# A change to a kernel

A Trainium2 kernel in Tile. Each change is traced through the code before it is run; then its result is given, and at the end why.

## The inputs

From the reference program:

~~~python
D_MODEL = 1024
BATCH = 1
SEQ = 1024
DEPTH = 1
CHUNK = 64
D_MIX = D_MODEL
HEAD_DIM = 64
SGU_WIDTH = D_MIX // 4
SGU_HEADS = SGU_WIDTH // HEAD_DIM
SGU_BLOCK = 128
S5_WIDTH = D_MIX // 4
S5_GROUP = 16
S5_N_GROUPS = S5_WIDTH // S5_GROUP
S5_STATE = 64
S5_DT_MIN = 0.001
S5_DT_MAX = 0.1
ATTN_WIDTH = D_MIX // 2
ATTN_HEADS = ATTN_WIDTH // HEAD_DIM
BAND_CHUNKS = 9
BAND = BAND_CHUNKS * CHUNK
MAX_REL = 256
IN_COLS = 2 * SGU_WIDTH + S5_WIDTH + 3 * ATTN_WIDTH
OUT_NORM_GROUP = 64
N_EXPERT_GROUPS = 4
EXPERTS_PER_GROUP = 4
N_EXPERTS = N_EXPERT_GROUPS * EXPERTS_PER_GROUP
TOP_K = 2
D_EXPERT = D_MODEL // 4
EPS = 1e-6
NEG_INF = -1e30
kernel_name = "hybrid_chunk_causal_parallel_heads_hmoe"
~~~

The reference program's inputs, by name, type and shape:

~~~text
x: float32 [1, 1024, 1024]
norm_mix: float32 [1, 1024]
w_in: float32 [1, 1024, 2304]
sgu_norm: float32 [1, 256]
sgu_w: float32 [1, 4, 128, 128]
sgu_b: float32 [1, 4, 128]
s5_lambda_re: float32 [1, 16, 64]
s5_lambda_im: float32 [1, 16, 64]
s5_log_dt: float32 [1, 16]
s5_b_re: float32 [1, 16, 64, 16]
s5_b_im: float32 [1, 16, 64, 16]
s5_c_re: float32 [1, 16, 16, 64]
s5_c_im: float32 [1, 16, 16, 64]
s5_d: float32 [1, 256]
s5_glu_w: float32 [1, 256, 256]
s5_glu_b: float32 [1, 256]
q_norm: float32 [1, 64]
k_norm: float32 [1, 64]
rel_bias: float32 [1, 8, 513]
out_norm: float32 [1, 1024]
w_out: float32 [1, 1024, 1024]
norm_ffn: float32 [1, 1024]
router_group_w: float32 [1, 1024, 4]
router_group_b: float32 [1, 4]
router_expert_w: float32 [1, 4, 1024, 4]
router_expert_b: float32 [1, 4, 4]
w_gate: float32 [1, 16, 1024, 256]
w_up: float32 [1, 16, 1024, 256]
w_down: float32 [1, 16, 256, 1024]
~~~

## The kernel

This version passes the check below. Parts that the changes do not touch are left out, as marked.

~~~python
import concourse.bass as bass
import concourse.tile as tile
from concourse import mybir
F32 = mybir.dt.float32
F32R = mybir.dt.float32r
BF = mybir.dt.bfloat16
I32 = mybir.dt.int32
AF = mybir.ActivationFunctionType
OP = mybir.AluOpType
AX = mybir.AxisListType
PSUM = bass.MemoryType.PSUM
DRAM = bass.MemoryType.DRAM
S = 1024
D = 1024
KD = 8
NT = 8
NH = 8
NG = 16
NE = 16
EPS = 1e-6
BIG = 1e30
MAGIC_I = 1597463007.0
RND = 12582912.0
SLOTS = 32
FARS = 9
FAR = {"z5_0", "z5_1", "kt", "vt", "y", "hg", "w1t", "w1", "cs", "cst", "zz", "f5", "w2", "tp5", "yT", "sg5", "sq5", "gluw", "x2", "h2", "rwd"}
def trunk(tc, A, dbg=None, upto="all"):
    nc = tc.nc
    pe, dve, act, pool, sp = nc.tensor, nc.vector, nc.scalar, nc.gpsimd, nc.sync
    stack = []
    def enter(cm):
        stack.append(cm)
        return cm.__enter__()
    consts = enter(tc.tile_pool(name="consts", bufs=1))
    slots = enter(tc.tile_pool(name="slots", bufs=1))
    raws = enter(tc.tile_pool(name="raws", bufs=4))
    small = enter(tc.tile_pool(name="small", bufs=4))
    work = enter(tc.tile_pool(name="work", bufs=2))
    dram = enter(tc.tile_pool(name="dram", bufs=1, space=DRAM))
    psum_cm = tc.tile_pool(name="psum", bufs=1, space=PSUM)
    psum = enter(psum_cm)
    def const(name, shape, dt=F32):
        return consts.tile(shape, dt, name=name)
    def slot(name, shape, dt=F32):
        return slots.tile(shape, dt, name=name, tag="far" if name in FAR else "slot", bufs=FARS if name in FAR else SLOTS)
    def raw(name, shape):
        return raws.tile(shape, F32, name=name, tag="raw")
    def big(name, shape, dt=F32):
        return psum.tile(shape, dt, name=name, tag="big", bufs=3)
    def acc(name, shape, dt=F32):
        return psum.tile(shape, dt, name=name, tag="acc", bufs=2)
    def bc(ap, shape):
        return ap.to_broadcast(shape)
    def dump(name, view):
        if dbg is not None and name in dbg:
            sp.dma_start(dbg[name], view)
    side = []
    def tick(n=1):
        while n and side:
            try:
                next(side[0])
                n -= 1
            except StopIteration:
                side.pop(0)
    def f32(ap):
        return ap.bitcast(F32)
    def rsqrt(out, ss, n, mean):
        p = out.shape[0]
        h = small.tile([128, 16], F32, name="rq_h", tag="rq_h")
        a = small.tile([128, 16], F32, name="rq_a", tag="rq_a")
        y = small.tile([128, 16], F32, name="rq_y", tag="rq_y")
        h, a, y = h[:p, :n], a[:p, :n], y[:p, :n]
        dve.tensor_scalar(h, ss, mean, EPS, op0=OP.mult, op1=OP.add)
        dve.tensor_scalar(y.bitcast(I32), h.bitcast(I32), -0.5, MAGIC_I, op0=OP.mult, op1=OP.add)
        for it in range(3):
            dve.scalar_tensor_tensor(a, y, -0.5, h, op0=OP.mult, op1=OP.mult)
            dve.tensor_tensor(a, a, y, op=OP.mult)
            dve.scalar_tensor_tensor(out if it == 2 else y, a, 1.5, y, op0=OP.add, op1=OP.mult)
    def split(hi, lo, src, eng_lo=None):
        act.activation(hi, src, AF.Copy)
        (eng_lo or dve).tensor_tensor(lo, src, f32(hi), op=OP.subtract)
    def mm3(out, ah, al, bh, bl, first, last):
        pe.matmul(out, ah, bh, start=first, stop=False)
        pe.matmul(out, ah, bl, start=False, stop=False)
        pe.matmul(out, al, bh, start=False, stop=last)
    x = A["x"].rearrange("b s d -> (b s) d")
    xt = {}
    def load_x(tb):
        t = slot("xt", [128, D])
        sp.dma_start(t, x[tb * 128:(tb + 1) * 128, :])
        return t
    iot = const("iot", [128, 128], I32)
    pool.iota(iot, pattern=[[1, 128]], base=0, channel_multiplier=-1)
    ident = const("ident", [128, 128])
    dve.tensor_scalar(ident, iot, 0.0, None, op0=OP.is_equal)
    def junk():
        return work.tile([128, D], BF, name="junk", tag="w2")
    def bcast_row(name, src, n):
        t = slot(name, [128, n])
        act.dma_start(t, bass.AP(tensor=src.tensor, offset=src.offset, ap=[[0, 128], [1, n]]))
        return t
    gmix = bcast_row("gmix", A["norm_mix"], D)
    hT = [slot(f"hTh{k}", [128, S], F32R) for k in range(KD)]
    lT = [slot(f"hTl{k}", [128, S], F32R) for k in range(KD)]
    w_in = A["w_in"]
    def load_w(c0, n):
        his, los = [], []
        per = 1024 // n
        for r in range(KD // per):
            rw = raw("rw", [128, per, n])
            sp.dma_start(rw, w_in[r * per * 128:(r + 1) * per * 128, c0:c0 + n]
                         .rearrange("(k p) c -> p k c", p=128))
            h = slot("wh", [128, per, n], F32R)
            l = slot("wl", [128, per, n], F32R)
            split(h, l, rw)
            his += [h[:, i] for i in range(per)]
            los += [l[:, i] for i in range(per)]
        return his, los
    def proj(out, sel, w):
        his, los = w
        for k in range(KD):
            mm3(out, hT[k][:, sel], lT[k][:, sel], his[k], los[k], k == 0, k == KD - 1)
    gz = []
    def sgu_proj(tb):
        a = acc("pj", [128, 512])
        proj(a, slice(tb * 128, (tb + 1) * 128), W["sgu"])
        if tb % 2 == 0:
            gz.append(slot("gz", [128, 2, 512]))
        act.activation(gz[tb // 2][:, tb % 2], a, AF.Gelu_apprx_tanh)
    W = {}
    for pr in range(4):
        xs = [load_x(2 * pr), load_x(2 * pr + 1)]
        ss = small.tile([128, 2], F32, name="ssx")
        rs = small.tile([128, 2], F32, name="rsx")
        for q in range(2):
            act.activation(junk(), xs[q], AF.Square, accum_out=ss[:, q:q + 1])
        rsqrt(rs, ss, 2, 1.0 / D)
        xn = []
        for q in range(2):
            t = slot("xn", [128, D])
            dve.scalar_tensor_tensor(t, xs[q], rs[:, q:q + 1], gmix, op0=OP.mult, op1=OP.mult)
            xn.append(t)
        for kq in range(2):
            p = big("hTp", [128, 4, 256])
            for q in range(2):
                for k in range(4):
                    kk = 4 * kq + k
                    pe.transpose(p[:, k, q * 128:(q + 1) * 128], xn[q][:, kk * 128:(kk + 1) * 128], ident)
            for k in range(4):
                kk = 4 * kq + k
                sl = slice(pr * 256, (pr + 1) * 256)
                split(hT[kk][:, sl], lT[kk][:, sl], p[:, k])
        if pr == 0:
            W["sgu"] = load_w(0, 512)
        sgu_proj(2 * pr)
        sgu_proj(2 * pr + 1)
    gsgu = bcast_row("gsgu", A["sgu_norm"], 256)
    sgb = const("sgb", [128, 4])
    act.dma_start(sgb, A["sgu_bT"])
    wsr = slot("wsr", [128, 2, 4, 128])
    act.dma_start(wsr[:, 0], A["sgu_wT"])
    pool.memset(wsr[64:128, 0, :, 0:64], 0.0)
    wsh = slot("wsh", [128, 2, 4, 128], F32R)
    split(wsh[:, 0], wsh[:, 1], wsr[:, 0])
    oa = []
    def sgu():
        for tq in range(2):
            gq_ = gz[2 * tq:2 * tq + 2]
            sv = small.tile([128, 4], F32, name="sv")
            rv = small.tile([128, 4], F32, name="rv")
            vn = slot("vn", [128, 4, 256])
            vh = slot("vh", [128, 4, 256], F32R)
            vl = slot("vl", [128, 4, 256], F32R)
            for t in range(4):
                g = gq_[t // 2][:, t % 2, 256:512]
                dve.tensor_tensor_reduce(out=vn[:, t], in0=g, in1=g, scale=1.0, scalar=0.0, op0=OP.mult, op1=OP.add,
                                         accum_out=sv[:, t:t + 1])
            rsqrt(rv, sv, 4, 1.0 / 256)
            for t in range(4):
                dve.scalar_tensor_tensor(vn[:, t], gq_[t // 2][:, t % 2, 256:512], rv[:, t:t + 1], gsgu,
                                         op0=OP.mult, op1=OP.mult)
            split(vh, vl, vn)
            yield
            p = big("sgup", [128, 4, 4, 64])
            for h in range(4):
                hs = slice(h * 64, (h + 1) * 64)
                mm3(p[:, h], wsh[:, 0, h], wsh[:, 1, h], vh[:, :, hs], vl[:, :, hs], True, True)
            o = slot("oa", [128, 4, 256])
            for h in range(4):
                hs = slice(h * 64, (h + 1) * 64)
                for t in range(2):
                    dve.scalar_tensor_tensor(o[:, 2 * t:2 * t + 2, hs], p[:, h, 2 * t:2 * t + 2], sgb[:, h:h + 1],
                                             gq_[t][:, :, hs], op0=OP.add, op1=OP.mult)
            yield
            if dbg is not None and "o_a" in dbg:
                sp.dma_start(dbg["o_a"].rearrange("(t p) c -> p t c", p=128)[:, 4 * tq:4 * tq + 4], o)
            sq = slot("sqa", [128, 16, 64])
            of = o.rearrange("p t (g c) -> p (t g) c", c=64)
            act.activation(sq, of, AF.Square)
            so = small.tile([128, 16], F32, name="so")
            ro = small.tile([128, 16], F32, name="ro")
            dve.tensor_reduce(so, sq, axis=AX.X, op=OP.add)
            rsqrt(ro, so, 16, 1.0 / 64)
            dve.tensor_tensor(of, of, bc(ro[:, :, None], [128, 16, 64]), op=OP.mult)
            oa.append(o)
            yield
    side.append(sgu())
    W["s5"] = load_w(512, 256)
    z5 = [slot(f"z5_{i}", [128, 8, 8, 16]) for i in range(2)]
    for j in range(8):
        a = acc("pj", [128, 256])
        proj(a, slice(j, S, 8), W["s5"])
        for i in range(2):
            act.activation(z5[i][:, :, 7 - j, :], a[:, i * 128:(i + 1) * 128].rearrange("p (g h) -> p g h", g=8), AF.Copy)
        tick()
    carve = {"t": slot("s5c", [128, 1024]), "o": 0}
    def tmp(shape, p=128):
        n = 1
        for q in shape[1:]:
            n *= q
        o = carve["o"]
        carve["o"] = o + n
        assert o + n <= 1024
        v = carve["t"][0:p, o:o + n]
        if len(shape) == 3:
            v = v.rearrange("p (a b) -> p a b", a=shape[1])
        if len(shape) == 4:
            v = v.rearrange("p (a b c) -> p a b c", a=shape[1], b=shape[2])
        return v
    lam = const("lam", [128, 2, NG])
    act.dma_start(lam, A["lam2"])
    ldt = const("ldt", [128, NG])
    act.dma_start(ldt, bass.AP(tensor=A["log_dt"].tensor, offset=A["log_dt"].offset, ap=[[0, 128], [1, NG]]))
    bc_in = slot("bc_in", [128, 4, NG, 16])
    act.dma_start(bc_in, A["bc2"])
    d5 = const("d5", [16, NG])
    act.dma_start(d5, A["s5_dT"])
    dt = const("dt5", [128, NG])
    act.activation(dt, ldt, AF.Exp)
    th = const("th5", [128, NG])
    dve.tensor_tensor(th, lam[:, 1], dt, op=OP.mult)
    lr = const("lr5", [128, NG])
    dve.tensor_tensor(lr, lam[:, 0], dt, op=OP.mult)
    I2PI_H = 0.159149169921875
    I2PI_L = 0.15915494309189535 - I2PI_H
# ... lines 246 to 264 left out
    SC = 6.283185
    def angles(eng, cs, mul, g0, ng, n, t1, t2):
        sh = [128, ng, n]
        m = bc(mul[:, None, :], sh)
# ... lines 269 to 278 left out
        act.activation(cs, cs, AF.Sin, scale=SC)
# ... lines 280 to 320 left out
    dve.tensor_scalar(nsgn, sgn, -1.0, None, op0=OP.mult)
    bcm = slot("bcm", [128, 4, NG, 16])
    bx, by = bc_in[:, 0], bc_in[:, 1]
    sh = [128, NG, 16]
    kr_b, ki_b = bc(kap[:, 0, :, None], sh), bc(kap[:, 1, :, None], sh)
    kt = tmp([128, NG, 16])
    kis = const("kis", [128, 1, NG])
    dve.tensor_scalar(kis[:, 0], kap[:, 1], sgn, None, op0=OP.mult)
    dve.tensor_tensor(bcm[:, 0], kr_b, bx, op=OP.mult)
    dve.tensor_tensor(kt, bc(kis[:, 0, :, None], sh), by, op=OP.mult)
    dve.tensor_tensor(bcm[:, 0], bcm[:, 0], kt, op=OP.add)
    dve.tensor_tensor(bcm[:, 1], kr_b, by, op=OP.mult)
    dve.tensor_scalar(bcm[:, 1], bcm[:, 1], sgn, None, op0=OP.mult)
    dve.tensor_tensor(kt, ki_b, bx, op=OP.mult)
    dve.tensor_tensor(bcm[:, 1], bcm[:, 1], kt, op=OP.subtract)
    dve.tensor_scalar(bcm[:, 2], bc_in[:, 2], nsgn, None, op0=OP.mult)
    dve.tensor_scalar(bcm[:, 3], bc_in[:, 3], -1.0, None, op0=OP.mult)
    P1, P2, P3, P4 = (bcm[:, i] for i in range(4))
    lagd = dram.tile([NG, 16, 15 * 16], F32, name="lagd")
    carve["t"], carve["o"] = slot("s5d", [128, 1024]), 0
    lags = tmp([128, NG, 16])
    zer = tmp([128, 2, 112])
    dve.memset(zer, 0.0)
    lt = lagd[:]
    sp.dma_start(bass.AP(tensor=lt.tensor, offset=lt.offset, ap=[[480, 128], [240, 2], [1, 112]]), zer)
    dg = tmp([16, NG, 16], 16)
    dve.tensor_tensor(dg, bc(d5[:, :, None], [16, NG, 16]), bc(ident[0:16, None, 0:16], [16, NG, 16]), op=OP.mult)
    glub = const("glub", [128, 256])
    act.dma_start(glub, bass.AP(tensor=A["glu_b"].tensor, offset=A["glu_b"].offset, ap=[[0, 128], [1, 256]]))
    y5 = [slot(f"y5_{i}", [128, 8, 128]) for i in range(2)]
    u5 = [slot(f"u5_{i}", [128, 8, 128]) for i in range(2)]
    def s5():
        for h in range(2):
            p = big("s5u", [128, 8, 128])
            for g in range(8):
                pe.transpose(p[:, g, :], z5[h][:, g].rearrange("p j h -> p (j h)"), ident)
            act.activation(u5[h], p, AF.Copy)
        yield
        sh = [128, 4, 8, 16]
        for b in range(4):
            g0 = 4 * b
            t = slot("w1t", [128, 2, 4, 8, 16])
            dve.tensor_tensor(t[:, 0], bc(akr[:, g0:g0 + 4, 0:8, None], sh), bc(P1[:, g0:g0 + 4, None, :], sh), op=OP.mult)
            pool.tensor_tensor(t[:, 1], bc(aki[:, g0:g0 + 4, 0:8, None], sh), bc(P2[:, g0:g0 + 4, None, :], sh), op=OP.mult)
            dve.tensor_tensor(t[:, 0], t[:, 0], t[:, 1], op=OP.add)
            p = big("s5a", [128, 2, 4, 128])
            for g in range(4):
                wg = t[:, 0, g].rearrange("p k h -> p (k h)")
                pe.matmul(p[:, 0, g, 0:16], wg, P3[:, g0 + g, :], start=True, stop=True)
                pe.transpose(p[:, 1, g, :], wg, ident)
            act.activation(lags[:, g0:g0 + 4, :], p[:, 0, :, 0:16], AF.Copy)
            w = slot("w1", [128, 2, 4, 128])
            act.activation(w[:, 0], p[:, 1], AF.Copy)
            act.activation(w[:, 1, :, 0:64], p[:, 1, :, 64:128], AF.Copy)
            act.activation(w[:, 1, :, 64:128], p[:, 1, :, 0:64], AF.Copy, scale=-1.0)
            dve.tensor_tensor(lags[0:16, g0:g0 + 4], lags[0:16, g0:g0 + 4], dg[:, g0:g0 + 4], op=OP.add)
            for l in range(8):
                sp.dma_start(bass.AP(tensor=lt.tensor, offset=lt.offset + g0 * 3840 + (7 + l) * 16,
                                     ap=[[240, 16], [3840, 4], [1, 16]]), lags[16 * l:16 * l + 16, g0:g0 + 4])
            yield
# ... lines 381 to 400 left out
            for g in range(4):
                dve.tensor_tensor_scan(zz[:, 1, g, :], bc(rad[:, g0 + g:g0 + g + 1], [128, 128]), zz[:, 0, g, :], 0.0,
                                       op0=OP.mult, op1=OP.add)
            f = slot("f5", [128, 2, 4, 128])
            pool.memset(f[:, :, :, 0:1], 0.0)
            for q in range(2):
                (dve if q else pool).tensor_tensor(f[:, q, :, 1:], cs[:, q, :, 0:127], zz[:, 1, :, 0:127], op=OP.mult)
            yield
            w2 = slot("w2", [128, 2, 4, 8, 16])
            ar, ai = bc(akr[:, g0:g0 + 4, 1:9, None], sh), bc(aki[:, g0:g0 + 4, 1:9, None], sh)
            p3, p4 = bc(P3[:, g0:g0 + 4, None, :], sh), bc(P4[:, g0:g0 + 4, None, :], sh)
            dve.tensor_tensor(w2[:, 0], ar, p3, op=OP.mult)
            pool.tensor_tensor(w2[:, 1], ai, p4, op=OP.mult)
            dve.tensor_tensor(w2[:, 0], w2[:, 0], w2[:, 1], op=OP.add)
            dve.tensor_copy(w2[0:64, 1], w2[64:128, 0])
            dve.tensor_scalar(w2[64:128, 1], w2[0:64, 0], -1.0, None, op0=OP.mult)
            tp = slot("tp5", [128, 4, 128])
            for jr in range(8):
                sp.dma_start(tp[16 * jr:16 * jr + 16], bass.AP(tensor=lt.tensor, offset=lt.offset + g0 * 3840 + jr * 16,
                                                               ap=[[240, 16], [3840, 4], [1, 128]]))
            yield
            py = big("s5y", [128, 4, 8, 16])
            for g in range(4):
                o = py[:, g].rearrange("p i h -> p (i h)")
                for q in range(2):
                    pe.matmul(o, f[:, q, g, :], w2[:, q, g].rearrange("p i h -> p (i h)"), start=(q == 0), stop=False)
                pe.matmul(o, u5[b // 2][:, (g0 + g) % 8, :], tp[:, g, :], start=False, stop=True)
            yo = y5[b // 2][:, :, (b % 2) * 64:(b % 2) * 64 + 64].rearrange("p i (g h) -> p g i h", g=4)
            act.activation(yo, py, AF.Gelu_apprx_tanh)
            yield
        gluw = slot("gluw", [128, 2, 256])
        act.dma_start(gluw, A["glu_w"].rearrange("(k p) n -> p k n", p=128))
        for iq in range(2):
            p = big("yTp", [128, 4, 2, 128])
            for i in range(4):
                for h in range(2):
                    pe.transpose(p[:, i, h, :], y5[h][:, 4 * iq + i, :], ident)
            yT = slot("yT", [128, 4, 2, 128])
            act.activation(yT, p, AF.Copy)
            yield
            a = big("glu", [128, 4, 256])
            for i in range(4):
                for h in range(2):
                    pe.matmul(a[:, i, :], yT[:, i, h, :], gluw[:, h, :], start=(h == 0), stop=(h == 1))
            sg = slot("sg5", [128, 4, 256])
            dve.tensor_tensor(sg, a, bc(glub[:, None, :], [128, 4, 256]), op=OP.add)
            act.activation(sg, sg, AF.Sigmoid)
            for h in range(2):
                pool.tensor_tensor(y5[h][:, 4 * iq:4 * iq + 4, :], y5[h][:, 4 * iq:4 * iq + 4, :],
                                   sg[:, :, h * 128:(h + 1) * 128], op=OP.mult)
            yield
        if dbg is not None and "o_b" in dbg:
            for h in range(2):
                sp.dma_start(dbg["o_b"].rearrange("(c i) n -> c i n", i=8)[:, :, h * 128:(h + 1) * 128], y5[h])
        for h in range(2):
            sq = slot("sq5", [128, 8, 2, 64])
            yv = y5[h].rearrange("p i (g c) -> p i g c", g=2)
            act.activation(sq, yv, AF.Square)
            s5s = small.tile([128, 8, 2], F32, name="s5s")
            r5s = small.tile([128, 8, 2], F32, name="r5s")
            dve.tensor_reduce(s5s, sq, axis=AX.X, op=OP.add)
            rsqrt(r5s.rearrange("p a b -> p (a b)"), s5s.rearrange("p a b -> p (a b)"), 16, 1.0 / 64)
            pool.tensor_tensor(yv, yv, bc(r5s[:, :, :, None], [128, 8, 2, 64]), op=OP.mult)
            yield
    side.append(s5())
    def qk_proj(name, w):
        out = []
        for tb in range(NT):
            a = acc("pj", [128, 512])
            proj(a, slice(tb * 128, (tb + 1) * 128), w)
            if tb % 2 == 0:
                out.append(slot(name, [128, 2, 512]))
                s16 = small.tile([128, 2, 8], F32, name="s16")
                r16 = small.tile([128, 2, 8], F32, name="r16")
            act.activation(out[-1][:, tb % 2], a, AF.Copy)
            sq = work.tile([128, 512], F32, name="sqk", tag="w2")
            act.activation(sq, a, AF.Square)
            dve.tensor_reduce(s16[:, tb % 2], sq.rearrange("p (h c) -> p h c", c=64), axis=AX.X, op=OP.add)
            if tb % 2 == 1:
                rsqrt(r16.rearrange("p a b -> p (a b)"), s16.rearrange("p a b -> p (a b)"), 16, 1.0 / 64)
                ov = out[-1].rearrange("p t (h c) -> p t h c", c=64)
                dve.tensor_tensor(ov, ov, bc(r16[:, :, :, None], [128, 2, 8, 64]), op=OP.mult)
            tick(3 if name == "kt" else 1)
        return out
    W["k"] = load_w(1280, 512)
    kt_ = qk_proj("kt", W["k"])
    W["q"] = load_w(768, 512)
    qt_ = qk_proj("qt", W["q"])
    W["v"] = load_w(1792, 512)
    vt = []
    for tb in range(NT):
        a = acc("pj", [128, 512])
        proj(a, slice(tb * 128, (tb + 1) * 128), W["v"])
        if tb % 2 == 0:
            vt.append(slot("vt", [128, 2, 512]))
        act.activation(vt[-1][:, tb % 2], a, AF.Copy)
        tick()
    tick(100)
    gqk = const("gqk", [128, 2])
    act.dma_start(gqk, A["qk2"])
    gq = const("gq", [128, 1])
    dve.tensor_scalar(gq, gqk[:, 0:1], -(64 ** -0.5), None, op0=OP.mult)
    gk = gqk[:, 1:2]
    bd = dram.tile([NH, 128, 767], F32, name="bd")
    bv = bd[:]
    rb = A["relx"]
    sp.dma_start(bv, bass.AP(tensor=rb.tensor, offset=rb.offset, ap=[[767, NH], [0, 128], [1, 767]]))
    nbias = []
    for h in range(NH):
        t = slot("nbias", [128, 640])
        sp.dma_start(t, bass.AP(tensor=bv.tensor, offset=bv.offset + h * 128 * 767 + 127, ap=[[766, 128], [1, 640]]))
        pool.tensor_scalar(t, t, -1.0, None, op0=OP.mult)
        pool.memset(t[0:64, 576:640], BIG)
        pool.memset(t[64:128, 0:64], BIG)
        nbias.append(t)
    kh, kl, q2s, oc = {}, {}, {}, []
    def q_T(i):
        pq = acc("pq", [128, 4, 128])
        for p_ in range(4):
            pe.transpose(pq[:, p_], qt_[i // 2][:, i % 2, p_ * 128:(p_ + 1) * 128], ident)
        q2 = slot("q2", [128, 8, 128], F32R)
        for r in range(2):
            rows, other = slice(64 * r, 64 * r + 64), slice(64 - 64 * r, 128 - 64 * r)
            act.activation(q2[rows, r:8:2], pq[rows], AF.Copy, scale=gq[rows])
            dve.scalar_tensor_tensor(q2[other, r:8:2], pq[rows], gq[rows], f32(q2[rows, r:8:2]),
                                     op0=OP.mult, op1=OP.subtract)
        q2s[i] = q2
    def k_T(i):
        pk = acc("pk", [128, 4, 128])
        for p_ in range(4):
            pe.transpose(pk[:, p_], kt_[i // 2][:, i % 2, p_ * 128:(p_ + 1) * 128], ident)
        kp, ks = i // 2, slice((i % 2) * 128, (i % 2) * 128 + 128)
        if i % 2 == 0:
            for hq in range(2):
                kh[hq, kp] = slot("kh", [128, 4, 256], F32R)
            kl[kp] = slot("kl", [128, 4, 256], F32R)
        for r in range(2):
            rows, other = slice(64 * r, 64 * r + 64), slice(64 - 64 * r, 128 - 64 * r)
            for hq in range(2):
                src = pk[rows, 2 * hq:2 * hq + 2]
# ... lines 541 to 545 left out
    def scores(i, h):
# ... lines 547 to 560 left out
        mn = small.tile([128, 1], F32, name="mn")
# ... lines 562 to 566 left out
    def weighted(i, h, st, ps):
# ... lines 568 to 582 left out
        if h4 == 3:
            oT = work.tile([64, 4, 128], F32, name="ocT", tag="w2")
            act.activation(oT, po, AF.Copy)
            p2 = acc("po2", [128, 4, 64])
            for q in range(4):
                pe.transpose(p2[:, q], oT[:, q], ident[0:64, 0:64])
            rl = small.tile([128, 4], F32, name="rl")
            dve.reciprocal(rl, ols[i][:, 4 * hh:4 * hh + 4])
            dve.tensor_tensor(oc[i // 2][:, i % 2, hh * 256:hh * 256 + 256].rearrange("p (h c) -> p h c", c=64), p2,
                              bc(rl[:, :, None], [128, 4, 64]), op=OP.mult)
    q_T(0)
    k_T(0)
    pend = []
    for i in range(NT):
        if i % 2 == 0:
            oc.append(slot("oc", [128, 2, 512]))
        ols[i] = small.tile([128, 8], F32, name="ol")
        for h in range(NH):
            pend.append((i, h) + scores(i, h))
            if len(pend) > 2:
                weighted(*pend.pop(0))
            if i + 1 < NT and h in (1, 4):
                (q_T if h == 1 else k_T)(i + 1)
    while pend:
        weighted(*pend.pop(0))
    if dbg is not None and "o_c" in dbg:
        for q in range(4):
            sp.dma_start(dbg["o_c"].rearrange("(t p) c -> p t c", p=128)[:, 2 * q:2 * q + 2], oc[q])
    gffn = bcast_row("gffn", A["norm_ffn"], D)
    gout = const("gout", [128, 2, KD])
    act.dma_start(gout, A["gT"])
    wr = slot("wr", [128, KD, 20])
    act.dma_start(wr, A["w_router"].rearrange("(k p) n -> p k n", p=128))
    dve.tensor_tensor(wr, wr, bc(gout[:, 1, :, None], [128, KD, 20]), op=OP.mult)
    br = const("br", [128, 20])
    act.dma_start(br, bass.AP(tensor=A["b_router"].tensor, offset=A["b_router"].offset, ap=[[0, 128], [1, 20]]))
    woh, wol = [], []
    for k in range(KD):
        rw = raw("rwo", [128, D])
        sp.dma_start(rw, A["w_out"][k * 128:(k + 1) * 128, :])
        h = slot("woh", [128, D], F32R)
        l = slot("wol", [128, D], F32R)
        act.activation(h, rw, AF.Copy, scale=gout[:, 0, k:k + 1])
        dve.scalar_tensor_tensor(l, rw, gout[:, 0, k:k + 1], f32(h), op0=OP.mult, op1=OP.subtract)
        woh.append(h)
        wol.append(l)
    oTb = []
    for h in range(2):
        p = big("oTbp", [128, 8, 128])
        for i in range(8):
            pe.transpose(p[:, i, :], y5[h][:, i, :], ident)
        oh = slot(f"oTbh{h}", [128, S], F32R)
        ol = slot(f"oTbl{h}", [128, S], F32R)
        split(oh.rearrange("p (c i) -> p i c", i=8), ol.rearrange("p (c i) -> p i c", i=8), p)
        oTb.append((oh, ol))
    out = A["out"]
    h2d = dram.tile([S, D], F32, name="h2d")
    lg = const("lg", [128, NT, 20])
    def o_pre(tb):
        oct_ = oc[tb // 2][:, tb % 2]
        sq = work.tile([128, 512], F32, name="sqc", tag="w2")
        act.activation(sq, oct_, AF.Square)
        s8 = small.tile([128, 8], F32, name="s8")
        r8 = small.tile([128, 8], F32, name="r8")
        dve.tensor_reduce(s8, sq.rearrange("p (h c) -> p h c", c=64), axis=AX.X, op=OP.add)
        rsqrt(r8, s8, 8, 1.0 / 64)
        ov = oct_.rearrange("p (h c) -> p h c", c=64)
        dve.tensor_tensor(ov, ov, bc(r8[:, :, None], [128, 8, 64]), op=OP.mult)
        p = big("oTp", [128, 6, 128])
        for k in range(6):
            src = oa[tb // 4][:, tb % 4, k * 128:(k + 1) * 128] if k < 2 else oct_[:, (k - 2) * 128:(k - 1) * 128]
            pe.transpose(p[:, k], src, ident)
        oh = slot("oTh", [128, 6, 128], F32R)
# ... lines 656 to 660 left out
        x2 = slot("x2", [128, D])
# ... lines 662 to 674 left out
    def o_post(tb, x2):
# ... lines 676 to 685 left out
        s1 = small.tile([128, 1], F32, name="s1")
        r1 = small.tile([128, 1], F32, name="r1")
        act.activation(junk(), x2, AF.Square, accum_out=s1)
# ... lines 689 to 692 left out
        ls = small.tile([20, 128], F32, name="ls", bufs=2)
# ... lines 694 to 696 left out
        h2 = slot("h2", [128, D])
        dve.scalar_tensor_tensor(h2, x2, r1, gffn, op0=OP.mult, op1=OP.mult)
        sp.dma_start(h2d[tsl, :], h2)
    pre, post = o_pre(0), None
    for tb in range(NT):
        nxt = o_pre(tb + 1) if tb + 1 < NT else None
        x2 = o_mm(tb, *pre)
# ... lines 704 to 708 left out
    def rt(name, shape, dt=F32):
        n = 1
        for q in shape[1:]:
            n *= q
        if dt == F32 and n >= 32 and carve["o"] + n <= 1024:
            return tmp(shape)
        return consts.tile(shape, dt, name=name)
# ... lines 716 to 721 left out
    def first(oh, val, top, m):
        dve.tensor_tensor(oh, val, bc(top[:, :, None], s3), op=OP.is_equal)
        dve.tensor_tensor(oh, oh, w4b, op=OP.mult)
        dve.tensor_reduce(m, oh, axis=AX.X, op=OP.max)
        dve.tensor_tensor(oh, oh, bc(m[:, :, None], s3), op=OP.is_equal)
# ... lines 727 to 752 left out
    w1 = rt("w1r", [128, NT])
    w2 = rt("w2r", [128, NT])
    dve.tensor_tensor(w2, em2, em1, op=OP.subtract)
    act.activation(w2, w2, AF.Exp)
    dve.tensor_scalar(w1, w2, 1.0, None, op0=OP.add)
    dve.reciprocal(w1, w1)
    dve.tensor_tensor(w1, w1, pg, op=OP.mult)
    dve.tensor_tensor(w2, w2, w1, op=OP.mult)
# ... lines 761 to 814 left out
    ps2 = enter(tc.tile_pool(name="ps2", bufs=1, space=PSUM))
    wgu, wd = A["w_gu"], A["w_down"]
    class Expert:
        def __init__(self, e):
            self.e = e
            self.g = {}
            self.d = {}
        def fetch_gu(self, i):
            t = slot("rwg", [128, 2, 512]) if i > 1 else raw("rwg", [128, 2, 512])
            sp.dma_start(t, wgu[self.e].rearrange("(p k) c -> p k c", k=8)[:, 2 * i:2 * i + 2, :])
            self.g[i] = [t]
        def fetch_d(self, r):
            t = slot("rwd", [128, D])
            sp.dma_start(t, wd[self.e, r * 128:(r + 1) * 128, :])
            self.d[r] = [t]
        def hi(self, which, i):
            pc = getattr(self, which)[i]
            h = slot(which + "h", [128, D], F32R)
            act.activation(h, pc[0].rearrange("p k c -> p (k c)") if which == "g" else pc[0], AF.Copy)
            pc.append(h)
        def lo(self, which, i, eng):
            pc = getattr(self, which)[i]
            l = slot(which + "l", [128, D], F32R)
            src = pc[0].rearrange("p k c -> p (k c)") if which == "g" else pc[0]
            eng.tensor_tensor(l, src, f32(pc[1]), op=OP.subtract)
            pc[0] = l
        def gu(self, k, r):
            l, h = self.g[k // 2]
            return [t[:, (k % 2) * 512:(k % 2) * 512 + 512].rearrange("p (m c) -> p m c", m=2)
                    [:, :, r * 128:(r + 1) * 128] for t in (h, l)]
        def dn(self, r, ns):
            l, h = self.d[r]
            return h[:, ns], l[:, ns]
    def places(tiles):
        n_ = len(tiles)
        mp = ps2.tile([128, 2, 5], F32, name="mp")[:, :n_]
# ... lines 851 to 853 left out
        mt = small.tile([128, 2, 6], F32, name="mt", bufs=8)[:, :n_]
        dve.tensor_copy(mt[:, :, 0:5], mp)
        ix = small.tile([128, 2, 1], I32, name="ix", bufs=8)[:, :n_]
# ... lines 857 to 861 left out
    class Tile:
        def __init__(self, ex, rke):
            self.ex, self.rke = ex, rke
            self.hg = self.th = None
        def find(self):
            self.oh = work.tile([128, NT, 128], BF, name="ohs", tag="ohs")
            dve.tensor_tensor(self.oh, bc(sio[:, None, :], [128, NT, 128]), bc(self.rke, [128, NT, 128]), op=OP.is_equal)
        def gather(self):
            self.hg = slot("hg", [128, D])
            pool.indirect_dma_start(out=self.hg, out_offset=None, in_=h2d[:, :],
                                    in_offset=bass.IndirectOffsetOnAxis(ap=self.ix, axis=0))
        def rows(self, q):
            if q == 0:
                self.hp = [None, None]
            self.hp[q] = ps2.tile([128, 4, 128], F32, name=f"hgp{q}")
            for k in range(4):
                pe.transpose(self.hp[q][:, k], self.hg[:, 4 * q + k:D:8], ident)
        def rows_split(self, q):
            if q == 0:
                self.th, self.tl = (slot(n_, [128, KD, 128], F32R) for n_ in ("hgh", "hgl"))
            ks = slice(4 * q, 4 * q + 4)
            split(self.th[:, ks], self.tl[:, ks], self.hp[q])
        def gate_up(self, r, k0=0, k1=KD):
            if k0 == 0:
                self.a = ps2.tile([128, 2, 128], F32, name="gup", bufs=2)
                if r == 0:
                    self.a0 = self.a
            for k in range(k0, k1):
                mm3(self.a, self.th[:, k], self.tl[:, k], *self.ex.gu(k, r), k == 0, k == KD - 1)
        def silu(self, r):
            a = self.a if r else self.a0
            if r == 0:
                self.sg, self.hh = {}, {}
            self.sg[r] = work.tile([128, 2, 128], F32, name="sg", tag="w2")
            act.activation(self.sg[r][:, 0], a[:, 0], AF.Silu)
        def gated(self, r):
            a = self.a if r else self.a0
            dve.scalar_tensor_tensor(self.sg[r][:, 1], a[:, 1], self.gate, self.sg[r][:, 0], op0=OP.mult, op1=OP.mult)
        def hid(self, r):
            if r == 0:
                self.p2 = ps2.tile([128, 2, 128], F32, name="hp")
            pe.transpose(self.p2[:, r], self.sg[r][:, 1], ident)
        def hid_split(self, r):
            self.hh[r] = work.tile([128, 2, 128], F32R, name="hh", tag="hh", bufs=4)
            split(self.hh[r][:, 0], self.hh[r][:, 1], self.p2[:, r])
        def down(self, r, nb):
            if r == 0 and nb == 0:
                self.py = ps2.tile([128, 2, 512], F32, name="yp")
            mm3(self.py[:, nb], self.hh[r][:, 0], self.hh[r][:, 1], *self.ex.dn(r, slice(nb * 512, nb * 512 + 512)),
                r == 0, r == 1)
        def copy(self, nb, eng):
            if nb == 0:
                self.y = slot("y", [128, D])
            o = self.y[:, nb * 512:nb * 512 + 512]
            if eng is act:
                act.activation(o, self.py[:, nb], AF.Copy)
            else:
                eng.tensor_copy(o, self.py[:, nb])
        def put(self):
            pool.indirect_dma_start(out=out[:, :], out_offset=bass.IndirectOffsetOnAxis(ap=self.ix, axis=0),
                                    in_=self.y, in_offset=None, compute_op=OP.add)
# ... lines 923 to 946 left out
    X = [Expert(e) for e in order]
    def ranks(e):
        return rk[:, :, e:e + 1]
    def later(e):
        t = small.tile([128, NT, 1], F32, name="re_", bufs=3)
        dve.tensor_scalar(t, ranks(e), -128.0, None, op0=OP.add)
        return t
# ... lines 954 to 977 left out
    for n, e in enumerate(order):
# ... lines 979 to 1040 left out
        with tc.If(v > 128):
            with tc.manual_schedule(engines=four):
                T1[n].whole()
            with tc.If(v > 256):
                with tc.For_i(256, v, 128):
# ... lines 1046 to 1051 left out
                    more.whole()
    return stack
def layout(inputs):
    import numpy as np
    i = {k: np.asarray(v) for k, v in inputs.items()}
    f = np.ascontiguousarray
    o = {"x": i["x"], "norm_mix": i["norm_mix"][0], "w_in": i["w_in"][0]}
    lr, li = i["s5_lambda_re"][0].T, i["s5_lambda_im"][0].T
    o["lam2"] = np.stack([np.concatenate([lr, lr]), np.concatenate([li, li])], 1)
    br, bi = (i[n][0].transpose(1, 0, 2) for n in ("s5_b_re", "s5_b_im"))
    cr, ci = (i[n][0].transpose(2, 0, 1) for n in ("s5_c_re", "s5_c_im"))
    o["bc2"] = np.stack([np.concatenate(p) for p in ((br, bi), (bi, br), (cr, ci), (ci, cr))], 1)
    o["log_dt"] = i["s5_log_dt"][0]
    o["s5_dT"] = i["s5_d"][0].reshape(16, 16).T
    o["glu_w"] = i["s5_glu_w"][0]
    o["glu_b"] = i["s5_glu_b"][0]
    o["sgu_norm"] = i["sgu_norm"][0]
    o["sgu_bT"] = i["sgu_b"][0].T
    o["sgu_wT"] = i["sgu_w"][0].transpose(2, 0, 1)
    o["qk2"] = np.stack([np.concatenate([i[n][0]] * 2) for n in ("q_norm", "k_norm")], 1)
    o["norm_ffn"] = i["norm_ffn"][0]
    o["gT"] = np.stack([i[n][0].reshape(8, 128).T for n in ("out_norm", "norm_ffn")], 1)
    o["w_out"] = i["w_out"][0]
    o["w_router"] = np.concatenate([i["router_group_w"][0], i["router_expert_w"][0].transpose(1, 0, 2).reshape(D, 16)], 1)
    o["b_router"] = np.concatenate([i["router_group_b"][0], i["router_expert_b"][0].reshape(16)])
    o["w_gu"] = np.concatenate([i["w_gate"][0], i["w_up"][0]], 2)
    o["w_down"] = i["w_down"][0]
    rb = i["rel_bias"][0]
    o["relx"] = np.concatenate([np.repeat(rb[:, 512:], 639 - 255, axis=1), rb[:, 129:512][:, ::-1]], axis=1)
    return {k: f(v) for k, v in o.items()}
def kernel(**inputs):
    import concourse.bacc as bacc
    from concourse.bass_utils import run_bass_kernel_spmd
    nc = bacc.Bacc("TRN2", target_bir_lowering=False, num_devices=1)
    arrays, A = {}, {}
    for name, a in layout(inputs).items():
        arrays[f"in_{name}"] = a
        A[name] = nc.dram_tensor(f"in_{name}", a.shape, mybir.dt.from_np(a.dtype), kind="ExternalInput").ap()
    A["out"] = nc.dram_tensor("out_0", (S, D), F32, kind="ExternalOutput").ap()
# ... lines 1091 to 1093 left out
    r = run_bass_kernel_spmd(nc, [arrays], core_ids=[0])
    return r.results[0]["out_0"].reshape(1, S, D)
~~~

## The check

Each version is built for the chip and then run in the instruction-level simulator with its race detector on. The run must end, and the outputs must be finite and agree with the reference within bounds. A version can fail by a data race, a semaphore race, a deadlock, NaN or inf, wrong values, a read of memory that it has not written, or a refusal by the build. The simulator fills memory that was never written with NaN and refuses most reads of bytes that still belong to an earlier tile. Tile gives a tile its slot at its first write; tiles of one tag take their slots in the order in which the code first writes them, while other ready work may be reordered; a deadlock over slots is found when the kernel is built.

## Change 1, to the kernel above

~~~diff
--- before.py
+++ after.py
@@ -23,7 +23,8 @@
 RND = 12582912.0
 SLOTS = 32
 FARS = 9
-FAR = {"z5_0", "z5_1", "kt", "vt", "y", "hg", "w1t", "w1", "cs", "cst", "zz", "f5", "w2", "tp5", "yT", "sg5", "sq5", "gluw", "x2", "h2", "rwd"}
+FAR = {"xt", "s5c", "bc_in", "bcm", "s5d", "z5_0", "z5_1", "wsr", "wsh", "vn", "vh", "vl", "oa", "sqa", "w1t", "w1",
+       "cs", "cst", "zz", "f5", "w2", "tp5", "yT", "sg5", "sq5", "gluw", "oc", "x2", "h2", "hg", "y", "rwd", "nrel"}
 def trunk(tc, A, dbg=None, upto="all"):
     nc = tc.nc
     pe, dve, act, pool, sp = nc.tensor, nc.vector, nc.scalar, nc.gpsimd, nc.sync
@@ -41,8 +42,9 @@
     psum = enter(psum_cm)
     def const(name, shape, dt=F32):
         return consts.tile(shape, dt, name=name)
-    def slot(name, shape, dt=F32):
-        return slots.tile(shape, dt, name=name, tag="far" if name in FAR else "slot", bufs=FARS if name in FAR else SLOTS)
+    def slot(name, shape, dt=F32, far=None):
+        far = name in FAR if far is None else far
+        return slots.tile(shape, dt, name=name, tag="far" if far else "slot", bufs=FARS if far else SLOTS)
     def raw(name, shape):
         return raws.tile(shape, F32, name=name, tag="raw")
     def big(name, shape, dt=F32):
@@ -99,19 +101,21 @@
         t = slot(name, [128, n])
         act.dma_start(t, bass.AP(tensor=src.tensor, offset=src.offset, ap=[[0, 128], [1, n]]))
         return t
-    gmix = bcast_row("gmix", A["norm_mix"], D)
+    gains = const("gains", [128, 3, KD])
+    act.dma_start(gains, A["gT"])
+    gmix, gout, gffn_ = (gains[:, i] for i in range(3))
     hT = [slot(f"hTh{k}", [128, S], F32R) for k in range(KD)]
     lT = [slot(f"hTl{k}", [128, S], F32R) for k in range(KD)]
     w_in = A["w_in"]
-    def load_w(c0, n):
+    def load_w(c0, n, far=0):
         his, los = [], []
         per = 1024 // n
         for r in range(KD // per):
             rw = raw("rw", [128, per, n])
             sp.dma_start(rw, w_in[r * per * 128:(r + 1) * per * 128, c0:c0 + n]
                          .rearrange("(k p) c -> p k c", p=128))
-            h = slot("wh", [128, per, n], F32R)
-            l = slot("wl", [128, per, n], F32R)
+            h = slot("wh", [128, per, n], F32R, far=r < far)
+            l = slot("wl", [128, per, n], F32R, far=r < far)
             split(h, l, rw)
             his += [h[:, i] for i in range(per)]
             los += [l[:, i] for i in range(per)]
@@ -121,47 +125,58 @@
         for k in range(KD):
             mm3(out, hT[k][:, sel], lT[k][:, sel], his[k], los[k], k == 0, k == KD - 1)
     gz = []
+    rs = const("rs", [128, NT])
     def sgu_proj(tb):
         a = acc("pj", [128, 512])
         proj(a, slice(tb * 128, (tb + 1) * 128), W["sgu"])
         if tb % 2 == 0:
             gz.append(slot("gz", [128, 2, 512]))
-        act.activation(gz[tb // 2][:, tb % 2], a, AF.Gelu_apprx_tanh)
+        act.activation(gz[tb // 2][:, tb % 2], a, AF.Gelu_apprx_tanh, scale=rs[:, tb:tb + 1])
     W = {}
+    xs = {0: load_x(0), 1: load_x(1)}
     for pr in range(4):
-        xs = [load_x(2 * pr), load_x(2 * pr + 1)]
-        ss = small.tile([128, 2], F32, name="ssx")
-        rs = small.tile([128, 2], F32, name="rsx")
-        for q in range(2):
-            act.activation(junk(), xs[q], AF.Square, accum_out=ss[:, q:q + 1])
-        rsqrt(rs, ss, 2, 1.0 / D)
-        xn = []
-        for q in range(2):
-            t = slot("xn", [128, D])
-            dve.scalar_tensor_tensor(t, xs[q], rs[:, q:q + 1], gmix, op0=OP.mult, op1=OP.mult)
-            xn.append(t)
         for kq in range(2):
             p = big("hTp", [128, 4, 256])
             for q in range(2):
                 for k in range(4):
                     kk = 4 * kq + k
-                    pe.transpose(p[:, k, q * 128:(q + 1) * 128], xn[q][:, kk * 128:(kk + 1) * 128], ident)
+                    pe.transpose(p[:, k, q * 128:(q + 1) * 128], xs[2 * pr + q][:, kk * 128:(kk + 1) * 128], ident)
             for k in range(4):
                 kk = 4 * kq + k
                 sl = slice(pr * 256, (pr + 1) * 256)
-                split(hT[kk][:, sl], lT[kk][:, sl], p[:, k])
+                act.activation(hT[kk][:, sl], p[:, k], AF.Copy, scale=gmix[:, kk:kk + 1])
+                dve.scalar_tensor_tensor(lT[kk][:, sl], p[:, k], gmix[:, kk:kk + 1], f32(hT[kk][:, sl]),
+                                         op0=OP.mult, op1=OP.subtract)
         if pr == 0:
             W["sgu"] = load_w(0, 512)
+            for tb in range(2, NT):
+                xs[tb] = load_x(tb)
+        ss = small.tile([128, 2], F32, name="ssx")
+        for q in range(2):
+            act.activation(junk(), xs[2 * pr + q], AF.Square, accum_out=ss[:, q:q + 1])
+        rsqrt(rs[:, 2 * pr:2 * pr + 2], ss, 2, 1.0 / D)
         sgu_proj(2 * pr)
         sgu_proj(2 * pr + 1)
-    gsgu = bcast_row("gsgu", A["sgu_norm"], 256)
+    W["s5"] = load_w(512, 256)
+    W["k"] = load_w(1280, 512)
+    rd = dram.tile([NT, 128], F32, name="rd")
+    rsp = acc("rsp", [NT, 128])
+    pe.transpose(rsp, rs, ident)
+    rst = const("rst", [NT, 128])
+    dve.tensor_copy(rst, rsp)
+    act.dma_start(rd, rst)
+    r8 = const("r8", [128, 8])
+    act.dma_start(r8, rd[:].rearrange("t (a j) -> (t a) j", j=8))
+    row256 = const("row256", [128, 256])
+    gsgu, glub = row256, row256
+    wsr = slot("wsr", [128, 4, 128])
+    act.dma_start(gsgu, bass.AP(tensor=A["sgu_norm"].tensor, offset=A["sgu_norm"].offset, ap=[[0, 128], [1, 256]]))
     sgb = const("sgb", [128, 4])
     act.dma_start(sgb, A["sgu_bT"])
-    wsr = slot("wsr", [128, 2, 4, 128])
-    act.dma_start(wsr[:, 0], A["sgu_wT"])
-    pool.memset(wsr[64:128, 0, :, 0:64], 0.0)
+    act.dma_start(wsr, A["sgu_wT"])
+    pool.memset(wsr[64:128, :, 0:64], 0.0)
     wsh = slot("wsh", [128, 2, 4, 128], F32R)
-    split(wsh[:, 0], wsh[:, 1], wsr[:, 0])
+    split(wsh[:, 0], wsh[:, 1], wsr)
     oa = []
     def sgu():
         for tq in range(2):
@@ -204,15 +219,6 @@
             dve.tensor_tensor(of, of, bc(ro[:, :, None], [128, 16, 64]), op=OP.mult)
             oa.append(o)
             yield
-    side.append(sgu())
-    W["s5"] = load_w(512, 256)
-    z5 = [slot(f"z5_{i}", [128, 8, 8, 16]) for i in range(2)]
-    for j in range(8):
-        a = acc("pj", [128, 256])
-        proj(a, slice(j, S, 8), W["s5"])
-        for i in range(2):
-            act.activation(z5[i][:, :, 7 - j, :], a[:, i * 128:(i + 1) * 128].rearrange("p (g h) -> p g h", g=8), AF.Copy)
-        tick()
     carve = {"t": slot("s5c", [128, 1024]), "o": 0}
     def tmp(shape, p=128):
         n = 1
@@ -345,8 +351,15 @@
     sp.dma_start(bass.AP(tensor=lt.tensor, offset=lt.offset, ap=[[480, 128], [240, 2], [1, 112]]), zer)
     dg = tmp([16, NG, 16], 16)
     dve.tensor_tensor(dg, bc(d5[:, :, None], [16, NG, 16]), bc(ident[0:16, None, 0:16], [16, NG, 16]), op=OP.mult)
-    glub = const("glub", [128, 256])
-    act.dma_start(glub, bass.AP(tensor=A["glu_b"].tensor, offset=A["glu_b"].offset, ap=[[0, 128], [1, 256]]))
+    side.append(sgu())
+    z5 = [slot(f"z5_{i}", [128, 8, 8, 16]) for i in range(2)]
+    for j in range(8):
+        a = acc("pj", [128, 256])
+        proj(a, slice(j, S, 8), W["s5"])
+        for i in range(2):
+            act.activation(z5[i][:, :, 7 - j, :], a[:, i * 128:(i + 1) * 128].rearrange("p (g h) -> p g h", g=8),
+                           AF.Copy, scale=r8[:, j:j + 1])
+        tick()
     y5 = [slot(f"y5_{i}", [128, 8, 128]) for i in range(2)]
     u5 = [slot(f"u5_{i}", [128, 8, 128]) for i in range(2)]
     def s5():
@@ -428,6 +441,7 @@
             yo = y5[b // 2][:, :, (b % 2) * 64:(b % 2) * 64 + 64].rearrange("p i (g h) -> p g i h", g=4)
             act.activation(yo, py, AF.Gelu_apprx_tanh)
             yield
+        act.dma_start(glub, bass.AP(tensor=A["glu_b"].tensor, offset=A["glu_b"].offset, ap=[[0, 128], [1, 256]]))
         gluw = slot("gluw", [128, 2, 256])
         act.dma_start(gluw, A["glu_w"].rearrange("(k p) n -> p k n", p=128))
         for iq in range(2):
@@ -463,6 +477,11 @@
             pool.tensor_tensor(yv, yv, bc(r5s[:, :, :, None], [128, 8, 2, 64]), op=OP.mult)
             yield
     side.append(s5())
+    nrel = slot("nrel", [NH, 767])
+    act.dma_start(nrel, A["relx"])
+    dve.tensor_scalar(nrel, nrel, -1.0, None, op0=OP.mult)
+    bd = dram.tile([NH, 128, 767], F32, name="bd")
+    bv = bd[:]
     def qk_proj(name, w):
         out = []
         for tb in range(NT):
@@ -472,28 +491,29 @@
                 out.append(slot(name, [128, 2, 512]))
                 s16 = small.tile([128, 2, 8], F32, name="s16")
                 r16 = small.tile([128, 2, 8], F32, name="r16")
-            act.activation(out[-1][:, tb % 2], a, AF.Copy)
+            act.activation(out[-1][:, tb % 2], a, AF.Copy, scale=rs[:, tb:tb + 1])
             sq = work.tile([128, 512], F32, name="sqk", tag="w2")
-            act.activation(sq, a, AF.Square)
+            act.activation(sq, a, AF.Square, scale=rs[:, tb:tb + 1])
             dve.tensor_reduce(s16[:, tb % 2], sq.rearrange("p (h c) -> p h c", c=64), axis=AX.X, op=OP.add)
             if tb % 2 == 1:
                 rsqrt(r16.rearrange("p a b -> p (a b)"), s16.rearrange("p a b -> p (a b)"), 16, 1.0 / 64)
                 ov = out[-1].rearrange("p t (h c) -> p t h c", c=64)
                 dve.tensor_tensor(ov, ov, bc(r16[:, :, :, None], [128, 2, 8, 64]), op=OP.mult)
-            tick(3 if name == "kt" else 1)
+            tick(4 if name == "kt" else 1)
         return out
-    W["k"] = load_w(1280, 512)
     kt_ = qk_proj("kt", W["k"])
-    W["q"] = load_w(768, 512)
+    for h in range(NH):
+        sp.dma_start(bd[h:h + 1], bc(nrel[h:h + 1, None, :], [1, 128, 767]))
+    W["q"] = load_w(768, 512, 2)
     qt_ = qk_proj("qt", W["q"])
-    W["v"] = load_w(1792, 512)
+    W["v"] = load_w(1792, 512, 1)
     vt = []
     for tb in range(NT):
         a = acc("pj", [128, 512])
         proj(a, slice(tb * 128, (tb + 1) * 128), W["v"])
         if tb % 2 == 0:
-            vt.append(slot("vt", [128, 2, 512]))
-        act.activation(vt[-1][:, tb % 2], a, AF.Copy)
+            vt.append(slot("vt", [128, 2, 512], far=True))
+        act.activation(vt[-1][:, tb % 2], a, AF.Copy, scale=rs[:, tb:tb + 1])
         tick()
     tick(100)
     gqk = const("gqk", [128, 2])
@@ -501,15 +521,10 @@
     gq = const("gq", [128, 1])
     dve.tensor_scalar(gq, gqk[:, 0:1], -(64 ** -0.5), None, op0=OP.mult)
     gk = gqk[:, 1:2]
-    bd = dram.tile([NH, 128, 767], F32, name="bd")
-    bv = bd[:]
-    rb = A["relx"]
-    sp.dma_start(bv, bass.AP(tensor=rb.tensor, offset=rb.offset, ap=[[767, NH], [0, 128], [1, 767]]))
     nbias = []
     for h in range(NH):
         t = slot("nbias", [128, 640])
         sp.dma_start(t, bass.AP(tensor=bv.tensor, offset=bv.offset + h * 128 * 767 + 127, ap=[[766, 128], [1, 640]]))
-        pool.tensor_scalar(t, t, -1.0, None, op0=OP.mult)
         pool.memset(t[0:64, 576:640], BIG)
         pool.memset(t[64:128, 0:64], BIG)
         nbias.append(t)
@@ -609,11 +624,9 @@
         for q in range(4):
             sp.dma_start(dbg["o_c"].rearrange("(t p) c -> p t c", p=128)[:, 2 * q:2 * q + 2], oc[q])
     gffn = bcast_row("gffn", A["norm_ffn"], D)
-    gout = const("gout", [128, 2, KD])
-    act.dma_start(gout, A["gT"])
     wr = slot("wr", [128, KD, 20])
     act.dma_start(wr, A["w_router"].rearrange("(k p) n -> p k n", p=128))
-    dve.tensor_tensor(wr, wr, bc(gout[:, 1, :, None], [128, KD, 20]), op=OP.mult)
+    dve.tensor_tensor(wr, wr, bc(gffn_[:, :, None], [128, KD, 20]), op=OP.mult)
     br = const("br", [128, 20])
     act.dma_start(br, bass.AP(tensor=A["b_router"].tensor, offset=A["b_router"].offset, ap=[[0, 128], [1, 20]]))
     woh, wol = [], []
@@ -622,8 +635,8 @@
         sp.dma_start(rw, A["w_out"][k * 128:(k + 1) * 128, :])
         h = slot("woh", [128, D], F32R)
         l = slot("wol", [128, D], F32R)
-        act.activation(h, rw, AF.Copy, scale=gout[:, 0, k:k + 1])
-        dve.scalar_tensor_tensor(l, rw, gout[:, 0, k:k + 1], f32(h), op0=OP.mult, op1=OP.subtract)
+        act.activation(h, rw, AF.Copy, scale=gout[:, k:k + 1])
+        dve.scalar_tensor_tensor(l, rw, gout[:, k:k + 1], f32(h), op0=OP.mult, op1=OP.subtract)
         woh.append(h)
         wol.append(l)
     oTb = []
@@ -1055,7 +1068,7 @@
     import numpy as np
     i = {k: np.asarray(v) for k, v in inputs.items()}
     f = np.ascontiguousarray
-    o = {"x": i["x"], "norm_mix": i["norm_mix"][0], "w_in": i["w_in"][0]}
+    o = {"x": i["x"], "w_in": i["w_in"][0]}
     lr, li = i["s5_lambda_re"][0].T, i["s5_lambda_im"][0].T
     o["lam2"] = np.stack([np.concatenate([lr, lr]), np.concatenate([li, li])], 1)
     br, bi = (i[n][0].transpose(1, 0, 2) for n in ("s5_b_re", "s5_b_im"))
@@ -1070,7 +1083,7 @@
     o["sgu_wT"] = i["sgu_w"][0].transpose(2, 0, 1)
     o["qk2"] = np.stack([np.concatenate([i[n][0]] * 2) for n in ("q_norm", "k_norm")], 1)
     o["norm_ffn"] = i["norm_ffn"][0]
-    o["gT"] = np.stack([i[n][0].reshape(8, 128).T for n in ("out_norm", "norm_ffn")], 1)
+    o["gT"] = np.stack([i[n][0].reshape(8, 128).T for n in ("norm_mix", "out_norm", "norm_ffn")], 1)
     o["w_out"] = i["w_out"][0]
     o["w_router"] = np.concatenate([i["router_group_w"][0], i["router_expert_w"][0].transpose(1, 0, 2).reshape(D, 16)], 1)
     o["b_router"] = np.concatenate([i["router_group_b"][0], i["router_expert_b"][0].reshape(16)])
~~~

### Trace

**Step 1. The hunks.**
- `FAR`: gains `xt, s5c, bc_in, bcm, s5d, wsr, wsh, vn, vh, vl, oa, sqa, oc, nrel` and loses `kt, vt`. `FARS` stays 9 and `SLOTS` 32.
- `slot(..., far=None)`: the tag can be chosen per call.
- `gains` [128,3,KD] replaces `gmix` and `gout`. `load_w(far=)` puts the first weight pairs in tag far.
- Front loop: raw `xs` is transposed, the gain is applied in the split, and `rs` [128,8] scales the outputs. All eight `xt` are loaded early. `W["s5"]` and `W["k"]` are loaded before their projections. New are `rsp` (tag acc), `rst`, `rd` and `r8`. `gsgu` and `glub` share `row256`. `wsr` becomes [128,4,128].
- `side.append(sgu())` and the z5 loop move below the S5 preamble, with scale `r8`.
- The `glub` DMA moves into `s5()`.
- `nrel` holds the negated `relx`, and `bd` is filled from it.
- `qk_proj` scales by `rs` and calls `tick(4)` for kt. q loads with far=2, v with far=1, and `vt` with far=True.
- The negation of `nbias` is removed. `gout` and `gffn_` become views. `gT` stacks three gains.

**Step 2. Arithmetic.** After the transpose the partition is feature `kk*128+p`. `gT[p,0,kk]` is `norm_mix.reshape(8,128).T[p,kk]`, the same feature. The projection output has tokens on partitions, so `rs[:, tb]` is the right scale. `rsqrt(rs[:, 2*pr:2*pr+2], ...)` writes it before `sgu_proj(2*pr)` reads it. `Square` with `scale` gives (rs·a)², consistent with the copy.

For S5, `slice(j, S, 8)` puts token 8p+j on partition p. `rd[t][c]` is token 128t+c, and `"t (a j) -> (t a) j"` gives row 16t+a, column j, which is token 8(16t+a)+j. The indices agree.

**Step 3. `row256`.** The last `gsgu` read is in the first segment of tq=1, the fourth tick of the z5 loop. The `glub` DMA is traced later, inside `s5()`, on the same tile. Tile sees a write after a read and orders them.

**Step 4. `nrel` and `bd`.** The source `bc(nrel[h:h+1, None, :], [1,128,767])` has one partition and a zero step of count 128. The Trainium skill, "DMA: Bandwidth & Descriptors", allows a source to repeat elements, while a destination must name each once, which `bd[h:h+1]` does. The sign is applied once, before the `BIG` memsets.

**Step 5. Tag "slot" (32) in the front part.** First writes in order:
- `hT` and `lT`: 16, live until the v projection ends.
- sgu weights: n=512 gives per=2, so 4 pairs, 8 tiles, total 24.
- `gz`: 4, total 28.
- The sgu weights free after `sgu_proj(7)`, leaving 20.
- s5 weights: per=4, 2 pairs, 4 tiles, total 24.
- k weights: 8 tiles, total 32.

The tag is exactly full here. The next "slot" writes are `y5`, `u5` and `kt`, after the z5 loop frees 4 and `sgu` frees the four `gz`. Everything therefore depends on the z5 loop and `sgu` finishing, and both now draw on tag far.

**Step 6. Tag "far" (9): do the holders release before the tenth tile is needed?** The eight `xt` fit in 9 and are released after the front loop. The first writes that follow, in code order:
1. `wsr` is written and released after `split`.
2. `wsh` is live until the `mm3` of tq=1. Live count 1.
3. `bc_in` is released after `bcm[:, 3]` is written.
4. `s5c` holds `kt` and any other `tmp` views. Lines 246–264 and 280–320 are left out, so whether `akr`, `aki` and `rad` are carved from it is not shown.
5. `bcm` holds P1..P4, read in `s5()` up to b=3. Live count 2.
6. `s5d` holds `lags`, `zer` and `dg`, read in `s5()` up to b=3. Live count 3.

Then the z5 loop runs, counting without `s5c`:
- j=0: `z5_0` and `z5_1` are written (5). Their readers are the transposes in `s5()`, after all eight j. The tick writes `vn`, `vh`, `vl` (8), and `vn` frees after `split(vh, vl, vn)` (7).
- j=1: the tick writes `oa` (8). `vh` and `vl` free after `mm3` (6).
- j=2: `sqa` is transient (7, then 6). `oa[0]` stays until `o_pre`.
- j=3: `vn`, `vh`, `vl` must coexist, since `vl` is computed from `vn` and `vh`. That gives 6+3 = 9, an exact fit without `s5c`, and 10 if `s5c` is still live.

If `s5c` is live, `vl` waits for a holder among wsh, s5c, bcm, s5d, z5×2, oa0, vn and vh. `wsh`, `vn` and `vh` need `vl` itself. `z5` frees after the transposes of `s5()`, which need only z5 j=7 and `big("s5u")`. The tile `s5u` shares its tag, of three slots, with `sgup` of tq=1, whose first write is earlier in code order and needs only `wsh` and `vh`. That would not by itself be a cycle.

**Step 7. Far pressure in `s5()`, printed lines only.** After `sgu`, the live tiles are bcm, s5d, oa0 and oa1 (4), since z5 frees after the first segment. `nrel` is first written before any `s5()` tick (5). Its readers are the `bd` DMAs, traced after `qk_proj("kt")` but dependent only on `nrel`. Ready work may be reordered, so it can free early.

Per b the sequence is `w1t`, `w1`, `cs`/`cst`, `zz`, `f5`, `w2`, `tp5`. `f = cs*zz` needs cs, zz and f together, and `py` needs f, w2 and tp5. The peak is base 4 or 5, plus possibly `s5c`, plus 3 to 4, so 8 to 10. Lines 381–400, which fix the lifetimes of `w1` and `cst`, are left out.

**Step 8. q and v weights in far.** kt gives 8×4 = 32 ticks. `sgu` finishes in the z5 loop. Its 6 yields take 6 ticks, and ticks 7 and 8 already run two segments of `s5()`. So the first `w1t` and `w1` are written before `nrel`, which corrects step 7. `s5()` has about 1+4×5+4+2 yields, so it drains within kt.

Then far holds oa0, oa1 and four q tiles (6), plus two v tiles (8). The q tiles free after the q projection, so oa×2, v×2 and vt×4 give 8, which fits.

In tag slot: hT 16, y5 2, kt 4, q weights 4 and qt 4 give 30. The v weights add 6 after the q weights free, giving 32, an exact fit once `u5` is free.

During kt: 16 + 8 k weights + y5 2 + u5 2 + kt 4 = 32, again exact.

**Step 9. Attention.** Far holds oa×2 and vt×4, which is 6. `oc` adds 4 tiles, each live until `o_pre`, giving 10 unless a `vt` frees.

`oc[3]` is first written at i=6. With a band of 640 keys, block i reads key blocks i−4..i, so `vt[0]` (blocks 0 and 1) is last read at i=5. Pending items of i=5 are traced before the first `oc[3]` write at h4=3, so the count is 9. The reads in `weighted` are left out.

Afterwards far holds oa×2 and oc×4, plus `xt`, `x2` and `h2`, which fits.

**Step 10. Forecast.** The indices, the alias and the broadcast DMA close. The slot counts land exactly on 32 and 9 from the printed lines, with no certain cycle. The riskiest place is `split(vh, vl, vn)` at tq=1. It fits at 9 if the last read of `s5c` is `dve.tensor_tensor(bcm[:, 1], bcm[:, 1], kt, op=OP.subtract)`, the last read that is printed. A slot deadlock there is the possible fault, but no printed line forces it, so a pass is forecast with low confidence.

Verdict before the run: it passes the check (chance of passing: 50 in 100).

### Result

The version passed the check.

## Why change 1 passed

A near version deadlocked:

~~~text
DeadlockException: Deadlock detected!
Tile vt_2222 (needed by I-2223, InstActivation from kernel.py::516) is waiting for a slot of tag 'slot' of pool 'slots' (bufs=32); all of that tag's slots are held by hTh0_81, hTh1_82, hTh2_83, hTh3_84, hTh4_85, hTh5_86, hTh6_87, hTh7_88, hTl0_89, hTl1_90, hTl2_91, hTl3_92, hTl4_93, hTl5_94, hTl6_95, hTl7_96, kt_1110, kt_1325, kt_1534, kt_1732, qt_1894, qt_1970, qt_2046, qt_2122, wh_2181, wh_2187, wh_2193, wl_2182, wl_2188, wl_2194, y5_0_1077, y5_1_1078.
Tile rwo_4108 (needed by I-4109, InstDMACopy from kernel.py::635) is waiting for a slot of tag 'raw' of pool 'raws' (bufs=4); all of that tag's slots are held by rwo_4084, rwo_4090, rwo_4096, rwo_4102.
[cut]
~~~

From that version to this one:

~~~diff
--- before.py
+++ after.py
@@ -24,5 +24,5 @@
 SLOTS = 32
 FARS = 9
-FAR = {"xt", "s5c", "bc_in", "bcm", "s5d", "z5_0", "z5_1", "wss", "wsh", "vn", "vh", "vl", "oa", "sqa", "w1t", "w1",
+FAR = {"xt", "s5c", "bc_in", "bcm", "s5d", "z5_0", "z5_1", "wsr", "wsh", "vn", "vh", "vl", "oa", "sqa", "w1t", "w1",
        "cs", "cst", "zz", "f5", "w2", "tp5", "yT", "sg5", "sq5", "gluw", "oc", "x2", "h2", "hg", "y", "rwd", "nrel"}
 def trunk(tc, A, dbg=None, upto="all"):
@@ -168,6 +168,7 @@
     r8 = const("r8", [128, 8])
     act.dma_start(r8, rd[:].rearrange("t (a j) -> (t a) j", j=8))
-    wss = slot("wss", [128, 1024])
-    gsgu, wsr = wss[:, 512:768], wss[:, 0:512].rearrange("p (h c) -> p h c", h=4)
+    row256 = const("row256", [128, 256])
+    gsgu, glub = row256, row256
+    wsr = slot("wsr", [128, 4, 128])
     act.dma_start(gsgu, bass.AP(tensor=A["sgu_norm"].tensor, offset=A["sgu_norm"].offset, ap=[[0, 128], [1, 256]]))
     sgb = const("sgb", [128, 4])
@@ -351,6 +352,4 @@
     dg = tmp([16, NG, 16], 16)
     dve.tensor_tensor(dg, bc(d5[:, :, None], [16, NG, 16]), bc(ident[0:16, None, 0:16], [16, NG, 16]), op=OP.mult)
-    glub = const("glub", [128, 256])
-    act.dma_start(glub, bass.AP(tensor=A["glu_b"].tensor, offset=A["glu_b"].offset, ap=[[0, 128], [1, 256]]))
     side.append(sgu())
     z5 = [slot(f"z5_{i}", [128, 8, 8, 16]) for i in range(2)]
@@ -443,4 +442,5 @@
             act.activation(yo, py, AF.Gelu_apprx_tanh)
             yield
+        act.dma_start(glub, bass.AP(tensor=A["glu_b"].tensor, offset=A["glu_b"].offset, ap=[[0, 128], [1, 256]]))
         gluw = slot("gluw", [128, 2, 256])
         act.dma_start(gluw, A["glu_w"].rearrange("(k p) n -> p k n", p=128))
@@ -513,5 +513,5 @@
         proj(a, slice(tb * 128, (tb + 1) * 128), W["v"])
         if tb % 2 == 0:
-            vt.append(slot("vt", [128, 2, 512], far=tb > 3))
+            vt.append(slot("vt", [128, 2, 512], far=True))
         act.activation(vt[-1][:, tb % 2], a, AF.Copy, scale=rs[:, tb:tb + 1])
         tick()
~~~

The deciding place is tag "slot" (`SLOTS = 32`) at the v projection. Live there are 16 `hT`/`lT` tiles, 4 `kt`, 4 `qt`, 2 `y5` and 6 v weight tiles, because `load_w(1792, 512, 1)` sends one of four pairs to tag far. The sum is 32, so no slot is left for `vt`.

`vt.append(slot("vt", [128, 2, 512], far=True))` keeps it right. Tag far then holds two `oa`, two v weight tiles and four `vt`, 8 of 9.

The near version had `far=tb > 3`, which put the tiles for tb 0 and 2 in tag "slot". Its message shows `vt_2222` waiting, and lists exactly those 32 holders. The `hT`/`lT` tiles and weights free only after the projection of tb 7. The `pj` tiles of tb 0 and 1 fill both `acc` slots until they are copied into that `vt`, so tb 2 cannot start. `kt`, `qt` and `y5` are read later, likely behind the same wait. The `rwo` wait likely follows, since `woh` and `wol` need the same tag.

The rule comes from the check's description and the message: a tile takes a slot at its first write and waits while all are held. Before the change `"vt"` stood in `FAR`.

On a chip. No chip run of this version is shown, and a pass in the simulator leaves that open.

The trace in hindsight. Step 8 decided it: its 32 in tag "slot" match the message's holders, with `vt` counted in far.

Step 8 is false in "ticks 7 and 8 already run two segments of `s5()`". `side.append(s5())` follows the z5 loop, so those ticks run nothing, and `nrel` precedes `w1t` and `w1`, as step 7 said. Step 7's "8 to 10" should be 7 to 10 (4+3, 5+1+4).

Steps 6, 7 and 9 and step 8's yield count rested on left-out lines. The result settles that `vl` at tq=1 and `oc[3]` get far slots. Step 10 ranked `vl` riskiest, while the near run failed at `vt`.

To carry over. When a change moves tiles between pool tags of fixed `bufs`, list each tag's live holders at every first write of a new tile. A full tag deadlocks if its holders free only after a loop that cannot finish until its output gets a slot of that tag.
